# A change to a kernel

A Trainium2 kernel in raw Bass. Each change is traced through the code before it is run; then its result is given, and at the end why.

## The inputs

From the reference program:

~~~python
D_MODEL = 1024
BATCH = 1
SEQ = 256
DEPTH = 1
HG_HEADS = 8
HG_DK = 128
HG_DV = D_MODEL // HG_HEADS
HG_CHUNK = 32
NSA_HEADS = 8
NSA_GROUPS = 2
NSA_REP = NSA_HEADS // NSA_GROUPS
NSA_DK = 128
NSA_DV = 128
CMP_BLOCK = 32
CMP_STRIDE = 16
CMP_HIDDEN = 128
SLC_BLOCK = 64
SLC_TOPK = 16
WINDOW = 512
Q_BLOCK = 64
FORCE_SCORE = 1e4
REL_BUCKETS = 32
REL_MAX_DIST = 128
N_GROUPS = 4
EXP_PER_GROUP = 8
N_EXPERTS = N_GROUPS * EXP_PER_GROUP
TOPK_IN_GROUP = 2
D_EXPERT = D_MODEL // 2
MOE_BLOCK = 128
ALPHA = (2 * DEPTH) ** 0.25
BETA = (8 * DEPTH) ** -0.25
SPLITS = (HG_HEADS * HG_DK, HG_HEADS * HG_DK, HG_HEADS * HG_DV, HG_HEADS * HG_DV,
          NSA_HEADS * NSA_DK,
          NSA_GROUPS * NSA_DK, NSA_GROUPS * NSA_DV,
          NSA_GROUPS * NSA_DK, NSA_GROUPS * NSA_DV,
          NSA_GROUPS * NSA_DK, NSA_GROUPS * NSA_DV,
          3 * NSA_HEADS, D_MODEL, D_MODEL)
D_IN = sum(SPLITS)
N_MEM = 256
HEAD_DIM = 64
ATT_HEADS = 4
CONV_WIDTH = 384
def setup_inputs(seed=0):
    out = dict(first_inputs(seed))
    for name, value in second_inputs(seed + 1).items():
        if name != "x":
            out[name + "_2"] = value
    return out
def setup_inputs(seed=0):
    import zlib
    import numpy as np
    out = dict(_drawn_inputs(seed))
    spreads = {}
    factors = {'b_in': 4.49,
     'hg_lb_logits': 2.859,
     'hg_norm_w': 3.356,
     'cmp_pos_k': 8.0,
     'cmp_w1_k': 3.097,
     'cmp_b1_k': 64.0,
     'cmp_pos_v': 7.038,
     'cmp_b1_v': 8.0,
     'router_grp_b': 8.0,
     'router_exp_b': 3.375,
     'norm_mem_g_2': 8.0,
     'conv_b_2': 25.287,
     'conv_ln_b_2': 51.697,
     'k_k_2': 43.848,
     'lnx_g_2': 13.402,
     'lnx_b_2': 64.0,
     'conv_ln_g_2': 8.0,
     'k_a_2': 2.706,
     'norm_ffn_g_2': 6.839,
     'r_k_2': 2.795}
    for name, (base, spread) in spreads.items():
        noise = np.random.default_rng([zlib.crc32(name.encode()), seed]).standard_normal(out[name].shape)
        drawn = base * np.exp(spread * noise) if base else spread * noise
        out[name] = __import__('jax').numpy.asarray(drawn.astype(out[name].dtype))
    for name, factor in factors.items():
        out[name] = (out[name] * factor).astype(out[name].dtype)
    return out
~~~

## The kernel

This version passes the check below. Parts that the changes do not touch are left out, as marked.

~~~python
from contextlib import ExitStack
import numpy as np
import concourse.bass as bass
from concourse import mybir
F32 = mybir.dt.float32
ALU = mybir.AluOpType
ACT = mybir.ActivationFunctionType
AX = mybir.AxisListType
P = 128
D = 1024
KC = D // P
T = 256
TT = T // P
# ... lines 14 to 17 left out
BANKS = 8
# ... lines 19 to 27 left out
def pack(parts):
    cols, at = {}, 0
    for k, v in parts.items():
        cols[k] = (at, v.shape[1])
        at += v.shape[1]
    return cols, np.concatenate([v.astype(np.float32) for v in parts.values()], 1)
# ... lines 34 to 60 left out
def scan_masks():
    t = np.arange(P)
    i, j = (t % CHUNK)[:, None], np.arange(CHUNK)[None, :]
    parts = {"bone": t[:, None] // 64 == t[None, :] // 64, "slot": np.tile(np.arange(CAP), (P, 1)),
             "eye32": i == j, "eye64": (t % 64)[:, None] == np.arange(64)[None, :]}
    for d, late in enumerate((i < j, i > j)):
        parts[f"strictT{d}"] = late
        parts[f"uptoT{d}"] = late | (i == j)
        for m in MERGES:
            parts[f"mergeT{m}_{d}"] = -1.0 * ((i // (2 * m) == j // (2 * m)) & (i // m != j // m) & late)
    return pack(parts)
CST, CST_A = constants()
MSK, MSK_A = scan_masks()
UP0 = 4
VA = dict(b=0, mg=52, l0=68, l1=76, hgn=84, nmix=92, nmem=100, nffn=108)
VB = dict(mu0=0, mu1=12, w0=24, a0=30, kk=36, ka=39, rk=42, lxg=45, lxb=48, cb=51, cg=54, cbb=57, b1k=60, b1v=61)
VROWS = (116, 62, 93, 64)
N_VEC = 23
PLAN1 = [("mod", 1), ("hT", 4), ("modc", 1), ("cols", 4), ("rel", 1), ("q", 4), ("f", 4), ("v", 4), ("g", 4), ("nq", 4),
# ... lines 80 to 87 stand in the diff
SPREAD = ("v", "g", "kvs", "kvw")
PLAN2 = [("h3T", 4), ("in2", 6), ("in2b", 2), ("w0", 2), ("w1", 2), ("gg", 2), ("a0", 2), ("a1", 2),
         ("kks", 2), ("vt", 2), ("ca", 1), ("bon", 2), ("qa", 1), ("matt", 14),
         ("gn1", 2), ("y2", 4), ("gn2", 2), ("h4T", 8), ("scoreT", 1), ("aff", 1), ("affT", 1), ("rankT", 1)]
def build(nc, A, out):
    with ExitStack() as ctx:
        def sb(name, n):
            return ctx.enter_context(nc.sbuf_tensor(name, [P, n], F32))
        sems = {}
        def S(name):
            if name not in sems:
                sems[name] = ctx.enter_context(nc.semaphore(name))
            return sems[name]
        ring = sb("ring", RING * TILE)
        brow = sb("brow", 3 * 512)
# ... lines 103 to 113 left out
        ps = ctx.enter_context(nc.psum_tensor("ps", [P, BANKS * 512], F32))
# ... lines 115 to 120 left out
        def v3(ap, b):
            return ap.rearrange("p (b c) -> p b c", b=b)
# ... lines 123 to 134 left out
        def J(name, i=0):
            return plan[name] + i
        def bank(j, n=512, rows=P):
            return ps[0:rows, (j % BANKS) * 512:(j % BANKS) * 512 + n]
        full = [S(f"bank{b}_full") for b in range(BANKS)]
        free = [S(f"bank{b}_free") for b in range(BANKS)]
        def is_full(eng, j):
            eng.wait_ge(full[j % BANKS], j // BANKS + 1)
        def is_out(eng, j):
            eng.wait_ge(free[j % BANKS], j // BANKS + 1)
        def all_out(eng, name, n):
            for i in range(n):
                is_out(eng, J(name, i))
        def frees(ins, j):
            return ins.then_inc(free[j % BANKS], 1)
# ... lines 150 to 197 left out
        def last_job(n):
# ... lines 199 to 211 left out
            return J(*{"kvs": ("vs", 1), "kvw": ("vw", 1), "cw2": ("vcmp", 0), "mem": ("vm1", 0), "router": ("logitT", 0),
# ... lines 213 to 255 left out
        g1row, g2row = v3(arena(5)[:, 0:1024], 1), v3(brow[:, 0:1024], 1)
        lnr = v3(arena(1), 2)
        tmp = arena(4)[:, 0:512]
        h2 = v3(arena(8), TT)
# ... lines 260 to 265 left out
        modc2 = st[:, 0:16]
# ... lines 267 to 310 left out
        logitT = arena(4)[0:36, 0:256]
# ... lines 312 to 314 left out
        lg, oh4, el2, oh1, oh2, comb = (small(o, n) for o, n in ((0, 36), (72, 4), (80, 32), (144, 32), (208, 32), (272, 32)))
        rt_exp = small(336, 4)
        gmax, gkm, m1, m2, rt_d = (rt[:, 856 + 2 * i:858 + 2 * i] for i in range(5))
        combT = arena(4)[0:NE1, 0:256]
        chosen, ones1, place = (arena(6)[0:NE1, 256 * i:256 * i + 256] for i in range(3))
        rank1, most = v3(rt[:, 872:936], TT), rt[0:1, 936:937]
        onep1, gatep1 = v3(arena(7), TT), v3(arena(5), TT)
# ... lines 322 to 333 left out
        def is_compact(eng):
            eng.wait_ge(S("spread_ready"), 1)
# ... lines 336 to 339 left out
        memn, memT = v3(arena(3), TT), v3(arena(7), KC)
        xn2 = v3(arena(6), TT)
        kmT, vm = v3(vv[:, 0:512], 2), v3(vv[:, 512:1024], 2)
# ... lines 343 to 539 left out
        def _(pool):
# ... lines 541 to 609 left out
            def gather1(turn, at):
                late = not isinstance(turn, int)
                cols = bass.ds(turn * CAP1 + CAP1 * at, CAP1) if late else slice(CAP1 * at, CAP1 * at + CAP1)
# ... lines 613 to 618 left out
            with pool.If(fits > 0):
                pool.wait_ge(S("spread_ready"), 2)
# ... lines 621 to 648 left out
            all_out(pool, "a1", 2)
# ... lines 650 to 662 left out
            all_out(pool, "in2b", 2)
# ... lines 664 to 690 left out
            all_out(pool, "h4T", 8)
            load(fg[0], A["final_norm_g_2"][0, 0:512].partition_broadcast(P), "fg_loaded")
            pool.wait_ge(S("onehot_ready"), 2)
            with pool.Fori(0, NE2 // 4) as i:
                for j in range(4):
                    pool.wait_ge(S("turned2"), i * 4 + (j + 1))
                    for t in range(TT):
                        ins = nc.gpsimd.tensor_copy(gateR2[:, t], mid(gatep[:, t, bass.ds(i * 128 + 32 * j, 32)], 4))
# ... lines 699 to 701 left out
        def _(act):
# ... lines 703 to 711 left out
            def parts(j, dst, i):
                is_full(act, j)
                frees(nc.scalar.copy(dst[:, i // 2, (i % 2) * 512:(i % 2) * 512 + 512], bank(j)), j)
# ... lines 715 to 722 left out
            for i, r in enumerate(VROWS):
                is_full(act, J("cols", i))
                frees(nc.scalar.copy(colv[:, i * 128:i * 128 + r], bank(J("cols", i), r)), J("cols", i))
            all_out(act, "cols", 4)
            is_full(act, J("rel"))
            frees(nc.scalar.copy(relsb, bank(J("rel"), rows=HEADS)), J("rel"))
            act.wait_ge(S("lb_logit"), 1)
            nc.scalar.activation(lb, lb, ACT.Sigmoid).then_inc(S("lb_sigmoid"), 1)
            def pair(job, j, dst, func, stack_col):
                is_full(act, job)
                for i in range(2):
                    ins = nc.scalar.activation(dst[:, 2 * j + i, :], v3(bank(job), 2)[:, i, :], func,
                                               bias=col(0, stack_col + 2 * j + i))
                frees(ins, job)
# ... lines 737 to 761 left out
            for i in range(2):
# ... lines 763 to 765 left out
                frees(nc.scalar.copy(hpart[:, i, :], bank(J("part", i), P)), J("part", i))
# ... lines 767 to 771 left out
            frees(nc.scalar.copy(kcmp, bank(J("kcmp"), 30)), J("kcmp"))
            is_full(act, J("vcmp"))
            frees(nc.scalar.copy(vcmp, v3(bank(J("vcmp"), 256, NBLK), 2)), J("vcmp"))
            for j in range(4):
# ... lines 776 to 778 left out
                for t in range(TT):
                    ins = nc.scalar.copy(KT[:, t, 2 * j * P:(2 * j + 2) * P].rearrange("p (h n) -> p h n", h=2),
                                         v4(bank(J("KT", j)), 2, 2)[:, :, t, :])
                frees(ins, J("KT", j))
            for h in range(HEADS):
# ... lines 784 to 788 left out
                ins = nc.scalar.copy(O[:, :, h, :], v3(bank(jO(h), 256), TT))
# ... lines 790 to 809 left out
            def carry(h):
                j = jT(h, 0)
                is_full(act, j)
                nc.scalar.copy(arena(1)[:, (h % 2) * 1024:(h % 2) * 1024 + 256], bank(j, 256))
                frees(nc.scalar.copy(arena(1)[0:NBLK, (h % 2) * 1024 + 256:(h % 2) * 1024 + 512],
                                     ps[0:NBLK, (j % BANKS) * 512 + 256:(j % BANKS) * 512 + 512]), j)
                j = jT(h, 1)
                is_full(act, j)
                frees(nc.scalar.copy(arena(1)[:, (h % 2) * 1024 + 512:(h % 2) * 1024 + 1024], bank(j)), j)
                j = jT(h, 2)
                is_full(act, j)
                frees(nc.scalar.copy(ONT[:, h, :], bank(j, 256)), j)
# ... lines 822 to 828 left out
            for i in range(2):
                parts(J("g1b", i), g1row, i)
            for j in range(4):
                is_full(act, J("memT", j))
                for i in range(2):
                    ins = nc.scalar.activation(memT[:, 2 * j + i, :], v3(bank(J("memT", j)), 2)[:, i, :], ACT.Copy,
                                               scale=col(0, VA["nmem"] + 2 * j + i))
                frees(ins, J("memT", j))
            def memory_values(t):
# ... lines 838 to 846 stand in the diff
                for i in range(2):
                    k = 2 * j + i
# ... lines 849 to 865 stand in the diff
                    act.wait_ge(S("up_full"), turn * 4 + (4 * at + f + 1))
                    if not isinstance(turn, int) or at > 0:
                        act.wait_ge(S("hid_ready"), turn * 4 + (4 * (at - 1) + f + 1))
                    nc.scalar.activation(silu[:, f, :], ps[:, f * 512:f * 512 + 256], ACT.Silu)\
                        .then_inc(S("silu_ready"), 1)
            fits = is_compact(act)
            with act.If(fits > 0):
                for b in range(BANKS):
                    act.sem_inc(free[b], 2)
                def gathered(g):
                    act.wait_ge(S("comb1_full"), g)
                    for k in range(4):
                        ins = nc.scalar.activation(XE1[:, k, :], ps[:, 1024 + 128 * k:1152 + 128 * k], ACT.Identity,
                                                   bias=modc2[:, k:k + 1], scale=modc2[:, 8 + k:9 + k])
                    ins.then_inc(S("xe1_ready"), 1)
                def silu1(turn, at):
                    act.wait_ge(S("sum1_ready"), turn + (at + 1))
                    nc.scalar.activation(sg1, sum1[0:32], ACT.Silu).then_inc(S("silu1_ready"), 1)
                def turned_out(turn, at):
                    m = at % 2
                    act.wait_ge(S("turned1"), turn + (at + 1))
                    nc.scalar.copy(HT1, ps[:, m * 512:m * 512 + 512]).then_inc(S("hidT1_ready"), 1)
                gathered(1)
                silu1(0, 0)
                for at in range(3):
                    turned_out(0, at)
                    silu1(0, at + 1)
                with act.Fori(0, NE1 // 4 - 1) as i:
                    gathered(i + 2)
                    for at in range(4):
                        turned_out(i * 4, 3 + at)
                        silu1(i * 4, 4 + at)
                turned_out(0, NE1 - 1)
            with act.If(fits < 1):
                act.wait_ge(S("spread_ready"), 2)
                for i in range(16):
                    is_full(act, J("comb", i))
                    frees(nc.scalar.copy(WB[:, 2 * i:2 * i + 2, :], v3(bank(J("comb", i)), 2)), J("comb", i))
# ... lines 904 to 907 left out
            last_sums = ps[:, 3072:4096]
# ... lines 909 to 924 left out
            for j in range(6):
                is_full(act, J("in2", j))
                frees(nc.scalar.copy(PR[:, 2 * j:2 * j + 2, 1:257], v3(bank(J("in2", j)), 2)), J("in2", j))
# ... lines 928 to 932 left out
            nc.scalar.copy(CA[:, 2, :], b[0][:, 0, :])
# ... lines 934 to 936 left out
            def low_rank(name, dst, func, stack_col):
                for i in range(2):
                    j = J(name, i)
                    is_full(act, j)
                    for c in range(2 * i, min(3, 2 * i + 2)):
                        o = bank(j)[:, (c % 2) * 256:(c % 2) * 256 + 256]
                        if func is None:
                            ins = nc.scalar.copy(dst[:, c, :], o)
# ... lines 945 to 966 left out
            for t in range(TT):
                is_full(act, J("vt", t))
                frees(nc.scalar.copy(VTOK[:, t, :], bank(J("vt", t), 384)), J("vt", t))
# ... lines 970 to 972 left out
            frees(nc.scalar.copy(CA[:, 0:2, :], v3(bank(J("ca")), 2)), J("ca"))
            is_full(act, J("qa"))
            frees(nc.scalar.copy(qa, v3(bank(J("qa")), 2)), J("qa"))
# ... lines 976 to 982 left out
            def mcarry(h):
                is_full(act, jM(f"T{h}"))
                frees(nc.scalar.copy(mprobT(h), v3(bank(jM(f"T{h}")), TT)), jM(f"T{h}"))
            def mout(i):
                is_full(act, jM(f"O{i}"))
                frees(nc.scalar.copy(MIX[:, i, :], bank(jM(f"O{i}"), 256)), jM(f"O{i}"))
# ... lines 989 to 1007 left out
            for p, pair in enumerate(PAIRS):
                for d, t in pair:
                    act.wait_ge(S("tok_full"), 6 * p + 3 * d + 1)
                    nc.scalar.copy(RHS[d][:, :, 0:64], v3(dbank(d, 2, 0, 384), 6)).then_inc(S("tok_out"), 1)
                    for i, (b, dst) in enumerate(((3, PTOK), (0, KTOK))):
                        act.wait_ge(S("tok_full"), 6 * p + 3 * d + i + 2)
                        nc.scalar.copy(dst[d], dbank(d, b, 0, 384)).then_inc(S("tok_out"), 1)
                for d, t in pair:
                    act.wait_ge(S("rhs_full"), 6 * p + d + 1)
                    nc.scalar.copy(RHS[d][:, :, 64:128], v3(dbank(d, 0, 0, 384), 6)).then_inc(S("solve_out"), 1)
                for lev in range(4):
                    for d, t in pair:
                        act.wait_ge(S("lev_full"), 16 * p + 4 * lev + 2 + d + 1)
                        nc.scalar.copy(X[d], dbank(d, 3, 192, 192)).then_inc(S("x_out"), 1)
# ... lines 1022 to 1029 left out
                for s in range(NC4):
                    n = NC4 * p + s
                    for d, t in pair:
# ... lines 1033 to 1035 left out
                        nc.scalar.copy(HS[d][(n + 1) % 2], v3(dbank(d, chunk_at(d, s), 192, 192), 3))\
# ... lines 1037 to 1056 left out
            frees(nc.scalar.copy(scoreT, bank(J("scoreT"), T, NE2)), J("scoreT"))
# ... lines 1058 to 1060 left out
            frees(nc.scalar.copy(work, bank(J("affT"), T, NE2)), J("affT"))
            act.wait_ge(S("router_bias_loaded"), 48)
            with act.Fori(0, NE2 // 4) as i:
                act.wait_ge(S("xe_full"), i + 1)
                for k in range(4):
                    ins = nc.scalar.activation(XE[:, k, :], ps[:, 1024 + 128 * k:1152 + 128 * k], ACT.Copy,
                                               scale=nffn8[:, k:k + 1])
                ins.then_inc(S("xe_ready"), 1)
                for j in range(4):
                    act.wait_ge(S("up2_tiles"), i * 8 + (2 * j + 2 + UP0))
                    nc.scalar.activation(hid2, ps[0:64, (j % 2) * 512:(j % 2) * 512 + 512], ACT.Silu)\
                        .then_inc(S("silu2_ready"), 1)
                    act.wait_ge(S("turned2"), i * 4 + (j + 2))
                    nc.scalar.copy(HT2, ps[:, (j % 2) * 512:(j % 2) * 512 + 512]).then_inc(S("hidT_ready"), 1)
                    act.wait_ge(S("down2_tiles"), i * 8 + (2 * j + 2))
                    nc.scalar.copy(YE, ps[:, 1024:1536]).then_inc(S("ye_ready"), 1)
            act.wait_ge(S("sum1_done"), NE2)
            nc.scalar.activation(XE[:], v3(ps[:, 3072:4096], KC), ACT.Square, accum_out=mv[:, 1, 0:1])\
                .then_inc(S("squared"), 1)
        @block.tensor
        def _(pe):
            turn = [0]
            def job(name, i=0):
                return start(J(name, i))
            def start(j):
                assert j == turn[0], (j, turn[0], plan)
                turn[0] += 1
                if j >= BANKS:
                    pe.wait_ge(free[j % BANKS], j // BANKS)
                return j
            def fills(ins, j):
                ins.then_inc(full[j % BANKS], 1)
# ... lines 1093 to 1102 left out
            def mm(o, lhsT, rhs, start=True, stop=True):
                return nc.tensor.matmul(o, lhsT, rhs, start=start, stop=stop)
# ... lines 1105 to 1151 left out
            def mod_rows(name, i0):
                for i in range(2):
                    j = job(name, i)
                    fills(mm(bank(j), C("fold")[:, i0 + i:i0 + i + 1].to_broadcast([P, P]), mod2), j)
# ... lines 1156 to 1172 left out
            j = job("rel")
            fills(mm(bank(j, rows=HEADS), rel, onehot), j)
            all_out(pe, "hT", 4)
# ... lines 1176 to 1200 left out
            j = job("gate")
# ... lines 1202 to 1205 left out
            for i in range(2):
                n = tile("cw1")
                pe.wait_ge(S("blocks_ready"), i + 1)
                j = job("part", i)
                for p in range(32):
                    q = p % 4
                    ins = mm(bank(j, P)[32 * q:32 * q + 32, :], blocks[i][:, 30 * p:30 * p + 32],
                             slot(n, (32, 128))[:, p, :], p < 4, p >= 28)
                fills(ins, j)
            for i in range(2):
                is_out(pe, J("part", i))
                j = job("hid", i)
                fills(mm(bank(j, 30), hpart[:, i, :], C("fold")), j)
            n = tile("cw2")
            is_out(pe, J("hid", 0))
            j = job("kcmp")
            fills(mm(bank(j, 30), slot(n, (2, 128))[:, 0, :], h1[:, 0, :]), j)
            is_out(pe, J("hid", 1))
            j = job("vcmp")
            for g in range(2):
                ins = mm(bank(j, rows=NBLK)[:, g * P:(g + 1) * P], h1[:, 1, g * NBLK:(g + 1) * NBLK],
# ... lines 1227 to 1229 left out
            for jj in range(4):
                j = job("KT", jj)
# ... lines 1232 to 1236 left out
            for jj in range(4):
                j = job("att", jj)
                for c in range(2):
                    for t in range(TT):
                        h = 2 * jj + c
                        ins = mm(v4(bank(j), 2, 2)[:, c, t, :], KI[:, h, t * P:(t + 1) * P], Q[:, h, t * P:(t + 1) * P])
                fills(ins, j)
            def updates(h):
                pe.wait_ge(S("vm_ready"), 2 * (h + 1))
                if h == 0:
                    all_out(pe, "KT", 4)
                for t in range(TT):
                    j = start(jU(h, t))
                    fills(mm(bank(j), KT[:, t, h * P:(h + 1) * P], VM[:, h % 2, t].rearrange("p c v -> p (c v)")), j)
# ... lines 1251 to 1275 left out
            def scores(h):
                g = h // 4
                j = start(jS(h, 0))
                for t in range(TT):
                    ins = mm(bank(j)[:, NBLK * t:NBLK * t + NBLK], NQ[:, h, t * P:(t + 1) * P],
                             kcmp[:, g * NBLK:(g + 1) * NBLK])
                fills(ins, j)
                for t in range(TT):
                    j = start(jS(h, 1 + t))
                    n = P * (t + 1)
                    for i, k in enumerate((ks, kw)):
                        ins = mm(bank(j)[:, i * n:(i + 1) * n], NQ[:, h, t * P:(t + 1) * P], k[:, g, 0:n])
# ... lines 1288 to 1292 left out
            def weigh(h):
# ... lines 1294 to 1311 left out
                parts = [[(vs[0][0], probT(h, 0)), (vs[1][0], probT(h, 1)),
# ... lines 1313 to 1315 left out
                for t in range(TT):
                    for i, (a, b) in enumerate(parts[t]):
                        ins = mm(bank(j)[:, t * P:(t + 1) * P], a, b, i == 0, i == len(parts[t]) - 1)
                fills(ins, j)
            all_out(pe, "nq", 4)
# ... lines 1321 to 1324 left out
            all_out(pe, "vs", 2)
            all_out(pe, "vw", 2)
# ... lines 1327 to 1338 left out
            all_out(pe, "OHT", 4)
# ... lines 1340 to 1346 left out
            mod_rows("g1b", 0)
# ... lines 1348 to 1352 left out
                        n_out.append(tile("wout"))
                    ins, j = token_half("y", 2 * t + half, slot(n_out[half], (8, 512)), 0, 512, MT, t)
                    fills(ins, j)
            def logits(name, turned, wt, n, per=2):
                j = job(name)
                for k in range(KC):
                    if k % per == 0:
                        is_out(pe, J(turned, k // per))
                    ins = mm(bank(j, T, n), wt[:, k, :], hT[:, k, :], k == 0, k == KC - 1)
# ... lines 1362 to 1373 stand in the diff
                for k in range(k0, k1):
# ... lines 1375 to 1380 stand in the diff
                for k in range(KC):
                    o = (k % 2) * 256 + t * P
                    ins = nc.tensor.transpose(bank(js[k // 2])[:, o:o + P], h2[:, t, k::KC], ident)
# ... lines 1384 to 1412 stand in the diff
            with pe.If(fits > 0):
                for b in range(BANKS):
                    pe.sem_inc(full[b], 2)
            with pe.If(fits < 1):
                for i in range(16):
                    j = job("comb", i)
                    for k in range(2):
                        e = 2 * i + k
                        ins = mm(bank(j)[:, k * 256:k * 256 + 256], ident[0:NE1, e:e + 1].to_broadcast([NE1, P]), combT)
                    fills(ins, j)
                for b in range(4, 8):
                    is_out(pe, max(J("comb", i) for i in range(16) if J("comb", i) % BANKS == b))
                    nc.tensor.matmul(ps[:, b * 512:b * 512 + 512], zeros[:, 0:P], zeros, start=True,
                                     stop=True, skip_group_check=True)
            for b in range(BANKS):
                j = max(q for q in range(turn[0]) if q % BANKS == b)
                is_out(pe, j)
            def arrived1(turn, pos):
                if pos in (4, 5):
                    pe.wait_ge((down_loaded, up_loaded)[pos - 4][0], 16)
                else:
                    n = N1 + ring1(pos)
                    pe.wait_ge(loaded[n % RING], (0 if isinstance(turn, int) else turn * 8) + load_count(n))
            def up(turn, at, pos):
                a, b = tile_at1(pos, (8, 512)), tile_at1(pos + 1, (8, 512))
                late = not isinstance(turn, int)
                for m in (0, 1):
                    arrived1(turn, pos + m)
                for f in range(4):
                    if late or at > 0:
                        pe.wait_ge(S("hid_ready"), turn * 4 + (4 * (at - 1) + f + 1))
                    for half, wt in enumerate((a, b)):
                        for k in range(KC):
                            ins = mm(ps[:, f * 512 + half * 256:f * 512 + half * 256 + 256],
                                     wt[:, k, f::4], hT[:, k, :], k == 0, k == KC - 1)
                    ins.then_inc(S("up_full"), 1)
            def down(turn, at, pos):
                wt = tile_at1(pos, (4, 1024))
                arrived1(turn, pos)
                for f in range(4):
                    pe.wait_ge(S("hid_ready"), turn * 4 + (4 * at + f + 1))
                    for t in range(TT):
                        for half in range(2):
                            b = 4 + 2 * t + half
                            ins = nc.tensor.matmul(ps[:, b * 512:b * 512 + 512],
# ... lines 1458 to 1461 left out
            def up_compact(turn, at, pos):
# ... lines 1463 to 1466 left out
                for k in range(4):
                    for q in range(4):
                        kk = 4 * (q // 2) + k
                        ins = mm(ps[32 * q:32 * q + 32, (at % 2) * 512:(at % 2) * 512 + 512], XE1[:, kk, 32 * (at % 4):32 * (at % 4) + 32],
                                 wt[q % 2][:, kk, :], k == 0, k == 3)
                ins.then_inc(S("up_full"), 4)
            def down_compact(turn, at, pos):
                u = ps[:, (at % 2) * 512:(at % 2) * 512 + 512]
# ... lines 1475 to 1485 left out
                for i in range(2):
                    for half in range(2):
                        for two in range(2):
                            q, f = 2 * half + two, 2 * two + i
                            ins = mm(ps[32 * q:32 * q + 32, 1024:1536], HT1[:, 32 * f:32 * f + 32],
                                     wt[:, f, half * 512:half * 512 + 512], i == 0, i == 1)
                ins.then_inc(S("down1_full"), 1)
                pe.wait_ge(S("ye1_out"), turn + (at + 1))
                for t in range(TT):
                    for half in range(2):
                        b, r = 4 + 2 * t + half, slice(64 * half, 64 * half + 64)
# ... lines 1497 to 1511 stand in the diff
                pe.wait_ge(S("spread_ready"), 3)
                for b in range(4, 8):
                    nc.tensor.matmul(ps[:, b * 512:b * 512 + 512], alpha_eye,
                                     x[:, (b - 4) // 2, b % 2 * 512:b % 2 * 512 + 512], start=True,
                                     stop=True, skip_group_check=True)
                down_compact(0, 0, 4)
                up_compact(0, 2, 5)
                down_compact(0, 1, 7)
                up_compact(0, 3, 8)
                down_compact(0, 2, 10)
                with pe.Fori(0, NE1 // 4 - 1) as i:
                    gather(i + 1)
# ... lines 1524 to 1528 left out
            def all_experts():
# ... lines 1530 to 1541 left out
                pe.sem_inc(S("first_done"), NE1)
# ... lines 1543 to 1548 left out
            for i in range(3):
                n = tile("in2")
                for c in range(2):
                    products(job("in2", 2 * i + c), slot(n, (8, 512)), 256 * c, hT, "h3T" if i + c == 0 else None)
# ... lines 1553 to 1560 left out
            for name, m, rows, src in (("w0", 0, slice(0, 64), 9), ("w1", 0, slice(64, 128), 9), ("gg", 2, slice(0, P), 11),
                                       ("a0", 1, slice(0, 64), 10), ("a1", 1, slice(64, 128), 10)):
                for i in range(2):
                    j = job(name, i)
                    for c in range(2 * i, min(3, 2 * i + 2)):
                        ins = mm(bank(j)[:, (c % 2) * 256:(c % 2) * 256 + 256], up2[rows, m, c * P:(c + 1) * P],
# ... lines 1567 to 1569 left out
            def block_sums(name, src):
                for i in range(2):
                    j = job(name, i)
                    for c in range(2 * i, min(3, 2 * i + 2)):
                        ins = mm(bank(j)[:, (c % 2) * 256:(c % 2) * 256 + 256], msk("bone"), src[:, c, :])
# ... lines 1575 to 1577 left out
            for t in range(TT):
                j = job("vt", t)
# ... lines 1580 to 1584 left out
            products(job("ca"), slot(n, (8, 512)), 256, hT)
            pe.wait_ge(S("bonus_terms"), 4)
            block_sums("bon", BON)
            products(job("qa"), slot(n, (8, 512)), 0, hT)
            is_out(pe, J("km"))
            is_out(pe, J("vm0"))
            is_out(pe, J("vm1"))
            is_out(pe, J("qa"))
            def mscore(h):
                j = start(jM(f"S{h}"))
                r = slice(64 * (h % 2), 64 * (h % 2) + 64)
                for t in range(TT):
                    ins = mm(v3(bank(j), TT)[:, t, :], qa[r, h // 2, t * P:(t + 1) * P], kmT[r, h // 2, :])
# ... lines 1598 to 1605 left out
            def mweigh(i):
# ... lines 1607 to 1609 left out
                for h in (2 * i, 2 * i + 1):
                    for m in range(TT):
                        ins = mm(bank(j, 256)[64 * (h % 2):64 * (h % 2) + 64, :], vm[:, m, 64 * h:64 * h + 64],
                                 mprobT(h)[:, m, :], m == 0, m == TT - 1)
                fills(ins, j)
            def conv(c):
# ... lines 1616 to 1619 left out
                for s in range(8):
                    for q in range(4):
                        g = 4 * c + q
                        ins = mm(bank(j)[32 * q:32 * q + 32, (c % 2) * 256:(c % 2) * 256 + 256], taps[g > 4][:, 8 * g + s - (40 if g > 4 else 0), :],
# ... lines 1624 to 1627 left out
            def channel_sums(name, src):
                j = start(jM(name))
                for c in range(3):
                    ins = mm(bank(j, 256), ones_square, src[:, c, :], c == 0, c == 2)
# ... lines 1632 to 1647 left out
            prior = [max(q for q in range(turn[0]) if q % BANKS == b) for b in range(BANKS)]
# ... lines 1649 to 1661 left out
            def pair_products(p, d, i):
# ... lines 1663 to 1670 left out
                for pc in range(3):
                    for c in range(NC4):
                        tc = slice(32 * c, 32 * c + 32)
                        for par in range(2):
                            r = slice(64 * par, 64 * par + 64)
# ... lines 1676 to 1679 left out
            def bonus(p, d, t):
                pe.wait_ge(S("prod_out"), 8 * p + 2 + 2 * d + 2)
                for h in range(HEADS6):
                    for c in range(NC4):
                        tc = slice(32 * c, 32 * c + 32)
# ... lines 1685 to 1687 left out
            def merge_first(p, d, lev):
                pe.wait_ge(S("om_out"), lev * 2 + (14 * p + 4 + d + 1))
                pe.wait_ge(S("x_out"), lev * 2 + (10 * p + d + 1))
                pe.sem_inc(S("level_begun"), 1)
# ... lines 1692 to 1696 left out
            def merge_second(p, d, lev):
                pe.wait_ge(S("lev_out"), lev * 4 + (16 * p + d + 1))
                pe.sem_inc(S("level_begun"), 1)
# ... lines 1700 to 1839 left out
            pe.sem_inc(S("up2_tiles"), UP0)
            pe.sem_inc(S("turned2"), 1)
# ... lines 1842 to 1890 left out
        def _(dve):
# ... lines 1892 to 1935 left out
            def mod_columns(j, dst, shift, scale):
# ... lines 1937 to 1941 left out
                dve.sem_inc(S("modc_ready"), 1)
# ... lines 1943 to 1974 left out
            def rows_added(name, i, dst, row):
# ... lines 1976 to 1979 left out
                for t in range(TT):
# ... lines 1981 to 1984 left out
                    dve.sem_inc(S("bias_added"), 1)
# ... lines 1986 to 2003 left out
            all_out(dve, "q", 4)
# ... lines 2005 to 2015 left out
            for h in range(HEADS):
# ... lines 2017 to 2019 left out
                for t in range(TT):
# ... lines 2021 to 2035 left out
                    if t == 1:
                        dve.sem_inc(free[j % BANKS], 1)
# ... lines 2038 to 2098 left out
            for i in range(4):
                j = J("br", 4 + i)
                is_full(dve, j)
                c = slice(2 * i, 2 * i + 2)
# ... lines 2103 to 2121 left out
            all_out(dve, "g1b", 2)
            def residual(j, gate, t, half, src):
                c = slice(half * 512, half * 512 + 512)
# ... lines 2125 to 2131 left out
            for t in range(TT):
# ... lines 2133 to 2144 left out
                ts(h2[:, t, :], x[:, t, :], mv[:, t, 0:1], rstd[:, t:t + 1], ALU.subtract, ALU.mult)\
                    .then_inc(S("h2_ready"), 1)
            m = v3(bank(J("modc2"), 16), KC)
            mod_columns(J("modc2"), [modc2[:, 0:8], modc2[:, 8:16]], m[:, :, 0], m[:, :, 1])
            modulated("h2T", modc2)
            say(nc.vector.memset(zeros, 0.0), "zeros_ready")
            j = J("route")
# ... lines 2152 to 2182 left out
            say(tt(comb, oh1, oh2, ALU.add), "comb_ready")
            is_out(dve, J("combT"))
            nc.vector.memset(ones1, 1.0)
            link(ts(chosen, combT, 0.0, None, ALU.is_gt))
            link(nc.vector.tensor_tensor_scan(place, ones1, chosen, 0.0, ALU.mult, ALU.add))
            link(tt(chosen, chosen, place, ALU.mult))
            say(ts(chosen, chosen, -1.0, None, ALU.add), "place_ready")
            j = J("rankT1")
            is_full(dve, j)
# ... lines 2192 to 2197 stand in the diff
            for t in range(TT):
                ins = tt(v3(onep1[:, t, P:], NE1 - 4), last(rank1[:, t, 4:], CAP1), mid(C("ekey"), NE1 - 4),
                         ALU.is_equal)
            link(ins)
            for t in range(TT):
                ins = tt(v3(gatep1[:, t, :], NE1), v3(onep1[:, t, :], NE1), last(comb[:, t, :], CAP1), ALU.mult)
            say(ins, "spread_ready")
            fits = dve.value_load(compact[0:1, 0:1], min_val=0, max_val=1)
            all_out(dve, "comb", 16)
            def hidden(turn, at):
                late = not isinstance(turn, int)
                wb = WB[:, turn + at, :]
                for f in range(4):
# ... lines 2211 to 2215 left out
                    tt(hid[:, f, :], hid[:, f, :], ps[:, f * 512 + 256:f * 512 + 512], ALU.mult)\
                        .then_inc(S("hid_ready"), 1)
            with dve.If(fits > 0):
                def gathered(g):
                    dve.wait_ge(S("comb1_full"), g)
                    for k in range(4, 8):
                        ins = ts(XE1[:, k, :], ps[:, 1024 + 128 * k:1152 + 128 * k], modc2[:, 8 + k:9 + k],
                                 modc2[:, k:k + 1], ALU.mult, ALU.add)
                    ins.then_inc(S("xe1_ready"), 1)
                def hidden1(turn, at):
                    u = ps[:, (at % 2) * 512:(at % 2) * 512 + 512]
# ... lines 2227 to 2232 left out
                def gained(turn, at):
                    dve.wait_ge(S("down1_full"), turn + (at + 1))
                    tt(YE1, ps[:, 1024:1536], gain1, ALU.mult).then_inc(S("ye1_out"), 1)
                gathered(1)
                all_out(dve, "g2b", 2)
                ts(alpha_eye, ident, ALPHA, None, ALU.mult)
                for half in range(2):
                    r = slice(64 * half, 64 * half + 64)
                    ins = ts(gain1[r], g2row[r, 0, 512 * half:512 * half + 512], 1.0, None, ALU.add)
                ins.then_inc(S("spread_ready"), 1)
                dve.wait_ge(S("spread_ready"), 3)
# ... lines 2244 to 2253 left out
            with dve.If(fits < 1):
# ... lines 2255 to 2260 left out
                for t in range(TT):
                    for half in range(2):
                        b, c = 4 + 2 * t + half, slice(half * 512, half * 512 + 512)
                        bk = ps[:, b * 512:b * 512 + 512]
                        stt(tmp, g2row[:, 0, c], 1.0, bk, ALU.add, ALU.mult).then_inc(S("general_done"), 1)
# ... lines 2266 to 2268 left out
            summed = v3(ps[:, 2048:4096], TT)
# ... lines 2270 to 2333 left out
            for i in range(2):
# ... lines 2335 to 2339 left out
                dve.sem_inc(S("kk_sums"), 1)
            def prepare(p, d, part):
                t = dict(PAIRS[p])[d]
                tk = slice(t * P, (t + 1) * P)
# ... lines 2344 to 2379 left out
            all_out(dve, "w0", 2)
            prepare(0, 0, 0)
            all_out(dve, "w1", 2)
# ... lines 2383 to 2412 left out
            for p, pair in enumerate(PAIRS):
                for d, t in pair:
                    dve.wait_ge(S("prod_full"), 4 * p + d + 1)
                    masked(ATM, d, slice(1, 3), 0, "strictT").then_inc(S("prod_out"), 1)
                for d, t in pair:
                    dve.wait_ge(S("prod_full"), 4 * p + 2 + d + 1)
                    masked(BT, d, slice(0, 4, 3), 0, "strictT").then_inc(S("prod_out"), 1)
                    masked(KR, d, slice(0, 4, 3), 96, "uptoT").then_inc(S("prod_out"), 1)
# ... lines 2421 to 2423 left out
                for d, t in pair:
                    masked(PR_, d, slice(1, 3), 96, "uptoT").then_inc(S("prod_out"), 1)
# ... lines 2426 to 2466 left out
            dve.sem_inc(S("y_done"), 1)
# ... lines 2468 to 2520 left out
            with dve.Fori(0, NE2 // 4) as i:
                dve.wait_ge(S("xe_full"), i + 1)
                tt(XE[:, 4:8, :], v3(ps[:, 1536:2048], 4), last(nffn8[:, 4:8], P), ALU.mult).then_inc(S("xe_ready"), 1)
                for j in range(4):
                    dve.wait_ge(S("silu2_ready"), i * 4 + (j + 1))
                    tt(hid2, hid2, ps[64:128, (j % 2) * 512:(j % 2) * 512 + 512], ALU.mult).then_inc(S("hid2_ready"), 1)
# ... lines 2527 to 2568 left out
~~~

## The check

Each version is built for the chip and then run in the instruction-level simulator with its race detector on. The run must end, and the outputs must be finite and agree with the reference within bounds. A version can fail by a data race, a semaphore race, a deadlock, NaN or inf, wrong values, a read of memory that it has not written, or a refusal by the build. The simulator fills memory that was never written with NaN and refuses most reads of bytes that still belong to an earlier tile.

## Change 1, to the kernel above

~~~diff
--- before.py
+++ after.py
@@ -80,8 +80,8 @@
          ("kvc", 2), ("ks", 1), ("vs", 2), ("kw", 1), ("vw", 2), ("gate", 1), ("part", 2), ("hid", 2), ("kcmp", 1), ("vcmp", 1),
          ("KT", 4), ("att", 4), ("head", 3 * HEADS), ("mg0", 2), ("OHT", 4),
          ("nsa", 6 * HEADS + 14), ("br", 8),
-         ("g1b", 2), ("y", 4), ("memT", 4), ("g2b", 2), ("modc2", 1),
-         ("h2T", 4), ("vm0", 1), ("logitT", 1), ("route", 1), ("km", 1), ("vm1", 1), ("combT", 1), ("rankT1", 1), ("comb", 16)]
+         ("g1b", 2), ("y", 4), ("memT", 4), ("modc2", 1), ("vm0", 1),
+         ("h2T", 4), ("vm1", 1), ("logitT", 1), ("route", 1), ("km", 1), ("combT", 1), ("g2b", 2), ("rankT1", 1), ("comb", 16)]
 IN2 = (2, 3, 4, 0, 1)
 ADA_BEFORE = ((0, 1, 2), (), (), (), (), (), (4, 5), ())
 ADA_WITHIN = ((3,), (), (), (), (), (), (6,), (7,))
@@ -838,9 +838,7 @@
                 j = J(f"vm{t}")
                 is_full(act, j)
                 frees(nc.scalar.copy(vm[:, t, :], bank(j, 256)), j)
-            is_full(act, J("modc2"))
-            for i in range(2):
-                parts(J("g2b", i), g2row, i)
+            memory_values(0)
             act.wait_ge(S("modc_ready"), 2)
             for j in (0, 2):
                 is_full(act, J("h2T", j))
@@ -849,17 +847,19 @@
                     ins = nc.scalar.activation(hT[:, k, :], v3(bank(J("h2T", j)), 2)[:, i, :], ACT.Identity,
                                                bias=modc2[:, k:k + 1], scale=modc2[:, 8 + k:9 + k])
                 frees(ins, J("h2T", j))
-            memory_values(0)
             is_full(act, J("logitT"))
             frees(nc.scalar.copy(logitT, bank(J("logitT"), T, 36)), J("logitT"))
             act.wait_ge(S("route_step"), 1)
             nc.scalar.activation(rt_exp, rt_exp, ACT.Exp).then_inc(S("route_exp"), 1)
-            is_full(act, J("km"))
-            frees(nc.scalar.copy(kmT, v3(bank(J("km")), 2)), J("km"))
             act.wait_ge(S("route_step"), 2)
             nc.scalar.activation(rt_d, rt_d, ACT.Exp).then_inc(S("route_exp"), 1)
             is_full(act, J("combT"))
             frees(nc.scalar.copy(combT, bank(J("combT"), T, NE1)), J("combT"))
+            is_full(act, J("km"))
+            frees(nc.scalar.copy(kmT, v3(bank(J("km")), 2)), J("km"))
+            is_full(act, J("modc2"))
+            for i in range(2):
+                parts(J("g2b", i), g2row, i)
             memory_values(1)
             def silus(turn, at):
                 for f in range(4):
@@ -1362,12 +1362,12 @@
                 fills(ins, j)
             pe.wait_ge(S("mem_normed"), 2)
             transposes("memT", memn)
-            mod_rows("g2b", 6)
             j = job("modc2")
             for k in range(KC):
                 for half in range(2):
                     ins = mm(bank(j)[64 * half:64 * half + 64, 2 * k:2 * k + 2], mod2[:, k::KC], C("fold")[:, 2 + half:6:2])
             fills(ins, j)
+            all_out(pe, "memT", 4)
             n_mem = tile("mem")
             mem_tile = slot(n_mem, (16, 256))
             def memory_values(j, t, k0, k1):
@@ -1375,6 +1375,7 @@
                     ins = mm(bank(j, 256), memT[:, k, t * P:(t + 1) * P], mem_tile[:, 8 + k, :], k == 0, k == KC - 1)
                 if k1 == KC:
                     fills(ins, j)
+            memory_values(job("vm0"), 0, 0, KC)
             js = [job("h2T", j) for j in range(4)]
             for t in range(TT):
                 pe.wait_ge(S("h2_ready"), t + 1)
@@ -1384,29 +1385,41 @@
                     if t == TT - 1 and k % 2 == 1:
                         fills(ins, js[k // 2])
                 if t == 0:
-                    all_out(pe, "memT", 4)
-                    memory_values(job("vm0"), 0, 0, KC)
+                    j_vm = job("vm1")
+                memory_values(j_vm, 1, 2 * t, 2 * t + 2)
             n = tile("router")
             logits("logitT", "h2T", slot(n, (8, 36)), 36)
+            memory_values(j_vm, 1, 4, 5)
             is_out(pe, J("logitT"))
             j = job("route")
             for t in range(TT):
                 ins = nc.tensor.transpose(bank(j)[:, 36 * t:36 * t + 36], logitT[:, t * P:(t + 1) * P], ident[0:36, 0:36])
             fills(ins, j)
             chunk_pair("km", 0, mem_tile, 0, memT)
-            j_vm = job("vm1")
-            memory_values(j_vm, 1, 0, 5)
             pe.wait_ge(S("comb_ready"), 1)
             j = job("combT")
             for t in range(TT):
                 ins = nc.tensor.transpose(bank(j, rows=NE1)[:, t * P:(t + 1) * P], comb[:, t, :], ident)
             fills(ins, j)
-            memory_values(j_vm, 1, 5, KC)
+            mod_rows("g2b", 6)
+            memory_values(j_vm, 1, 5, 6)
             pe.wait_ge(S("place_ready"), 1)
             j = job("rankT1")
             for t in range(TT):
                 nc.tensor.transpose(bank(j)[:, NE1 * t:NE1 * t + NE1], chosen[:, t * P:(t + 1) * P], ident[0:NE1, 0:NE1])
             fills(nc.tensor.transpose(bank(j, rows=1)[:, 64:64 + NE1], place[:, T - 1:T], ident[0:NE1, 0:NE1]), j)
+            memory_values(j_vm, 1, 6, KC)
+            def gather(g):
+                cols = slice(0, P) if isinstance(g, int) else bass.ds(g * P, P)
+                for k in range(KC):
+                    for t in range(TT):
+                        ins = mm(ps[:, 1024 + 128 * k:1152 + 128 * k], h2[:, t, k::KC], onep1[:, t, cols], t == 0,
+                                 t == TT - 1)
+                ins.then_inc(S("comb1_full"), 1)
+            is_out(pe, J("vm1"))
+            is_out(pe, J("logitT"))
+            pe.wait_ge(S("spread_ready"), 1)
+            gather(0)
             pe.wait_ge(S("zeros_ready"), 1)
             fits = is_compact(pe)
             is_out(pe, J("combT"))
@@ -1497,15 +1510,7 @@
                         ins = nc.tensor.matmul(ps[:, b * 512:b * 512 + 512], HT1[r, 256 + t * P:256 + (t + 1) * P],
                                                YE1[r, :], start=False, stop=True, skip_group_check=True)
                     ins.then_inc(S(("first_done", "down_done")[t]), 1)
-            def gather(g):
-                cols = slice(0, P) if isinstance(g, int) else bass.ds(g * P, P)
-                for k in range(KC):
-                    for t in range(TT):
-                        ins = mm(ps[:, 1024 + 128 * k:1152 + 128 * k], h2[:, t, k::KC], onep1[:, t, cols], t == 0,
-                                 t == TT - 1)
-                ins.then_inc(S("comb1_full"), 1)
             def compact_experts():
-                gather(0)
                 pe.wait_ge(S("xe1_ready"), 2)
                 up_compact(0, 0, 0)
                 up_compact(0, 1, 2)
@@ -2192,6 +2197,7 @@
             link(nc.vector.tensor_reduce(most, bank(j, rows=1)[:, 64:64 + NE1], AX.X, ALU.max))
             ts(compact[0:1, 0:1], most, float(CAP1), None, ALU.is_le)
             carried(ts(rank1, v3(bank(j, 64), TT), -1.0, float(NE1), ALU.mult, ALU.add), j)
+            is_full(dve, J("vm1"))
             for t in range(TT):
                 ins = tt(v3(onep1[:, t, 0:P], 4), last(rank1[:, t, 0:4], CAP1), mid(C("ekey"), 4), ALU.is_equal)
             say(ins, "spread_ready")
~~~

### Trace

1. The hunks in diff order.
- PLAN1: `g2b` moves behind `combT`, `vm0` in front of `h2T`, `vm1` in front of `logitT`. Job numbers and banks change.
- ACT, first hunk: the `modc2` wait and the `g2b` copies into `g2row` leave; `memory_values(0)` takes their place.
- ACT, second hunk: `km` is copied after `combT`, then come the `modc2` wait, the `g2b` copies and `memory_values(1)`.
- PE: `mod_rows("g2b", 6)` moves behind `combT`, and `vm0` is computed before `h2T`. `vm1` is split in five pieces, and `gather` is defined and `gather(0)` issued before the `If`.
- PE, `compact_experts`: `gather(0)` leaves.
- DVE: `is_full(dve, J("vm1"))` is added before the first write of `onep1`.

2. Job numbers. The entries through `nq` sum to 31. `kvc` to `vcmp` bring 46, `KT` 50, `att` 54, `head` (24) 78, `mg0` 80, `OHT` 84, `nsa` (62) 146 and `br` 154. The new order is g1b 154-155, y 156-159, memT 160-163, modc2 164, vm0 165, h2T 166-169, vm1 170. Then logitT 171, route 172, km 173, combT 174, g2b 175-176, rankT1 177, comb 178-193. The old order also had rankT1 at 177 and comb at 178, so everything later keeps its banks.

3. Does the `assert j == turn[0]` in `start` hold? PE asks for memT, modc2, vm0, four h2T, vm1 (inside `t == 0`, after the `js` list), logitT, route, km, combT, g2b twice, rankT1. That is the plan order. The assert passes.

4. Bank waits. modc2 (bank 4) waits for y0, vm0 (5) for y1, h2T (6, 7, 0, 1) for y2, y3, memT0, memT1. vm1 (2) waits for memT2, logitT (3) for memT3, route (4) for modc2, km (5) for vm0. combT (6) waits for h2T0, g2b (7, 0) for h2T1 and h2T2, rankT1 (1) for h2T3. Each predecessor is freed by ACT or DVE before it needs the new job. modc2 is freed by DVE in `mod_columns`, ahead of its route work. No cycle here.

5. Can ACT and PE block each other? ACT takes vm0, h2T, logitT, the two Exps, combT, km, g2b, vm1. PE stops at `comb_ready`, which needs both Exps, and ACT reaches them without km. PE stops at `place_ready`, which needs combT out, and ACT copies combT before km. vm1 fills after rankT1. DVE handles rankT1 and only then waits for vm1, and PE issues vm1's last pieces with no wait on DVE in between. PE's later `spread_ready >= 1` follows that DVE wait. It closes.

6. vm1's accumulation: pieces 0-2 (t=0), 2-4 (t=1), 4-5, 5-6, 6-8. `k == 0` starts and `k == KC - 1` stops; all eight k appear once. Between pieces PE writes banks 6, 7, 0, 1, 3, 4, 5, 6, 7, 0 and 1, never bank 2. The Trainium skill's PSUM page says a `first_mm` clears bits only in its own bank's quadrants, so the partial sum survives. `j_vm` is bound before its first use. The memory tile is taken before vm0, and `all_out(pe, "memT", 4)` now stands before the first read of `memT`.

7. `memT` and `onep1` are both `arena(7)`. Does DVE overwrite `memT` while PE reads it? vm1's last two k are issued after rankT1, so rankT1 being full no longer covers them. The added `is_full(dve, J("vm1"))` asks for `full[2] >= 22`. That value is reached by vm1's final matmul, and the km matmuls were issued earlier. The Trainium skill (TensorE) states that matmuls complete in program order. This closes the write-after-read.

8. `gather(0)` writes columns 1024 to 2047, banks 2 and 3. Their last jobs are vm1 (170) and logitT (171). `is_out` on each demands `free >= 22`, met by ACT's copies. Its operand `onep1[:, t, 0:128]` is covered by `spread_ready >= 1`, since `say` marks the last of the two writes. DVE next writes columns from P on, disjoint from the slice read. `h2` was read by the transposes under `h2_ready`. This closes.

9. The uncompact branch: comb 178 and 179 overwrite banks 2 and 3 from PE, with `start=True`, after the gather. Nobody reads the gathered values there, and each `comb1_full` wait printed for this layer stands inside `fits > 0`. In the compact branch `gathered(1)` waits for `comb1_full >= 1`, and the first `up_compact` (bank 0) follows `is_out` on every bank, which includes the g2b copy in bank 0. The loop gathers i+1 after that, unchanged. `XE1` can be written somewhat earlier than before; its address is left out. ACT enters the branch only after its own copies, and DVE only after `all_out(dve, "comb", 16)` and its own writes.

10. Semaphore totals. In the compact branch ACT adds 2 to each `free` and PE 2 to each `full`, for comb's two jobs per bank. Bank 7 ends at g2b (22), then 24; bank 0 at g2b (23), then 25; bank 1 at rankT1 (23), then 25. `all_out(dve, "g2b", 2)` asks for `free[7] >= 22` and `free[0] >= 23`. ACT's own g2b copies reach these before its bulk increment. This closes.

11. `g2row` and `mod2`. Previously `is_full(act, J("modc2"))` stood before the copies, and modc2 came after both g2b matmuls. So the wait covered every read of `mod2`. Now modc2 is earlier, and the wait says nothing about g2b 1. Part 0 is written into `brow[:, 0:512]` as soon as g2b 0 is full, while g2b 1 may still read `mod2`. Is `mod2` in those columns? Its definition is left out, as is that of `zeros`, which DVE clears after `mod_columns(J("modc2"), ...)`, now before g2b reads `mod2`. If part 0 shares bytes with `mod2`, there is a data race; if `zeros` does, g2b reads cleared values. `brow` has 1536 columns and `g2row` takes 1024, so a 512-column `mod2` could lie clear of it. The printed lines do not settle this.

12. Early `vm0`: `vm[:, 0]` is `vv[:, 512:768]`, now written before h2T. No printed DVE or PE line between `y` and h2T reads `vv`; the omitted lines could. The ring's release of the memory tile names vm1 in `last_job`. Its fill needs only the router tile, taken directly after the memory tile, so a later release delays loads without a printed cycle.

13. Weighing. Job order, banks, accumulation, the new `arena(7)` overlap and the early gather all close. The riskiest new access is DVE's `onep1` write over `memT`, closed by `is_full(dve, J("vm1"))`. The open risk is the weakened guard around `mod2`, which would show as a data race if the buffers overlap. On the printed lines the forecast is a pass, with that race as the main alternative.

Verdict before the run: it passes the check (chance of passing: 60 in 100).

### Result

The version failed with a data race.

~~~text
RaceCondition: Single-core race (core 0)
WRITE(brow) without proper synchronization with prior op READ(brow) which is PE instruction #1253, but this WRITE is only synchronized with PE instructions through #1252.
Prior Instruction I-3218 :  PE Matmult wait:S[bank0_free]>=22 out=[dt.float32@ps_set:[[4096, 128], [1, 512]]] in=[dt.float32@brow_set:[[1536, 128], [1, 512]], dt.float32@cst_set+528:[[587, 128], [0, 128]]] start_tensor_calc=True stop_tensor_calc=True tile_size=(128, 128) tile_position=(0, 0)  update:S[bank0_full]++1
Current Instruction I-1139 : ACT TensorCopy wait:S[bank7_full]>=22 out=[dt.float32@brow_set:[[1536, 128], [1, 512]]] in=[dt.float32@ps_set+3584:[[4096, 128], [1, 512]]]  update:S[bank7_free]++1
~~~

## Trying a fix

Step 11 found it. ACT's I-1139, at `bank7_full` >= 22, is the g2b 0 copy into brow columns 0-511; PE's I-3218, #1253, is g2b 1 reading `mod2` there. ACT is ordered only through #1252, so part 0 must wait for g2b 1.

~~~diff
--- before.py
+++ after.py
@@ -858,5 +858,5 @@
             is_full(act, J("km"))
             frees(nc.scalar.copy(kmT, v3(bank(J("km")), 2)), J("km"))
-            is_full(act, J("modc2"))
+            is_full(act, J("g2b", 1))
             for i in range(2):
                 parts(J("g2b", i), g2row, i)
~~~

The wait asks for `full[0]` >= 23, raised by g2b 1; PE order puts modc2 and g2b 0 before it, so every printed read of `mod2` is done. PE issues g2b 1 after h2T2 is out and without waiting for ACT's g2b or km copies, so no cycle appears. `bank0_free` and `bank7_free` keep their totals. The early `gather(0)`, the general branch and left-out buffer overlaps remain the main risk; a pass is likely. Chance of passing: 77 in 100.

The patched version failed with a semaphore race.

~~~text
SemaphoreRace: Activation (I-1158) increments semaphore 110:bank2_free from 22 to 24 and is not ordered after PE (I-3229)'s wait for it >= 22, which can be met by Activation (I-1143) (incremented it to 22) and also by this update: on hardware the wait may pass after either.
~~~

### A second try, on top of the first

The brow race is gone; another fault it hid now shows. I-3229 is PE's new `is_out(pe, J("vm1"))` before `gather(0)`: job 170, bank 2, `free[2]` >= 22. I-1143, ACT's `vm1` copy, brings it to 22; I-1158, `act.sem_inc(free[b], 2)`, to 24. ACT reaches that increment after `spread_ready`, which DVE posts once vm1 is full, not once it is copied. So the increment is ordered neither after PE's wait nor after the copy's completion. Before the change PE's waits on bank 2 after the `If` counted comb too. A repair must order the bulk increment after the counted ones. ACT waiting on jobs 170 to 177 first does so for every bank, including 7 and 0, where the late g2b copies are now the last jobs.

~~~diff
--- before.py
+++ after.py
@@ -871,4 +871,6 @@
             fits = is_compact(act)
             with act.If(fits > 0):
+                for i in range(BANKS):
+                    is_out(act, J("comb") - BANKS + i)
                 for b in range(BANKS):
                     act.sem_inc(free[b], 2)
~~~

Jobs 170 to 177 cover each bank once, so each `free` has its pre-comb count before ACT adds 2, and PE's waits for vm1 and logitT count only increments ordered before that. The jobs' copies stand earlier in ACT's order or, for route and rankT1, in DVE's ahead of `spread_ready`, so no cycle arises. Totals do not change. A left-out waiter or an overlap of `XE1` could still fail; a pass is likely. Chance of passing: 80 in 100.

The patched version passed the check.

The run confirms both patches together; the patched version was not run on a chip. It cures both faults and keeps the late `g2b`, the split `vm1` and the early `gather(0)`. The eight waits order more than the message asked, which concerned bank 2 alone; those on the other banks were not tested apart. They give up ACT's right to raise the counts while its own copies are in flight. The second try's "A repair must order the bulk increment after the counted ones" was too strict: an increment ordered after PE's wait would be safe as well. That DVE frees the bank of `route` before `spread_ready` stands in lines left out. A wait for `vm1` alone, or `is_out` in place of DVE's `is_full(dve, J("vm1"))`, would also order the increment on bank 2; neither was run.

## Why change 1 failed

A write must be ordered after every earlier read of the same bytes. Before the change `modc2` was job 166, behind both `g2b` jobs, and PE completes matmuls in program order, so `is_full(act, J("modc2"))` covered both reads of `mod2`. The Trainium skill says engines run independently and synchronize only through semaphores, so a chip may also give matmul 176 overwritten operands. How often is not run.

The second fault has its own rule. For a wait for at least a count, an increment that the wait did not count is safe when it is ordered after the wait, or after the increments that the wait counted. ACT's bulk increment was ordered after neither. With the `vm1` copy unfinished, bank 2's count could go from 21 to 23, PE's wait for 22 could pass, and `gather(0)` could overwrite bank 2 while ACT still read it. Before the change `gather(0)` stood behind the waits on every bank that follow the `If`, and these counted the comb jobs too.

The trace in hindsight. Step 11 reached the exact pair and left it open: "a 512-column `mod2` could lie clear of it. The printed lines do not settle this." Step 13 turned that open question into a forecast of a pass.

The printed code spoke strongly. In the kernel before the change, no printed ACT line reads the `modc2` bank, since DVE's `mod_columns` does, and `parts` has its own `is_full` for each `g2b` half. So `is_full(act, J("modc2"))` in front of the copies had no visible use but to hold the `g2row` writes behind the last read of `mod2`. It is strong evidence that the two share bytes, though the allocation is not printed.

The other worry in step 11, `zeros` against `mod2`, has no support: the patched version keeps that order and passes.

Step 8 closed too early. It took `free >= 22` on bank 2 as "met by ACT's copies", but the bulk increment could help to meet it as well. Step 10 says the `g2b` copies reach their counts "before its bulk increment", though the issue order on ACT does not prove that the copies have completed. Step 9's "ACT enters the branch only after its own copies" makes the same slip, and step 13 counts the early gather among what closes. DVE's `g2b` wait was safe for another reason: `all_out(dve, "comb", 16)` stands before it and asks for the full counts.

To carry over. When a job is moved past a job whose completion another engine waits for, ask which reads that wait covered through PE's in-order completion. A wait on a bank that the waiting engine never reads is likely guarding an operand buffer. When a wait for a low count is added or moved ahead of a bulk increment, check that the increment is ordered after the wait, or after the completions that the wait counts and not only after their issue.
